# A change to a kernel

A Trainium2 kernel in raw Bass. Each change is traced through the code before it is run; then its result is given, and at the end why.

## The inputs

From the reference program:

~~~python
D_MODEL = 1024
BATCH = 1
SEQ = 512
DEPTH = 1
DEC_BATCH = 1
DEC_SEQ = 1024
PAST_LEN = 128
GRID_W = 64
N_Q_HEADS = 8
N_KV_HEADS = 2
GQA_GROUP = N_Q_HEADS // N_KV_HEADS
HEAD_DIM = 64
ATTN_WIDTH = N_Q_HEADS * HEAD_DIM
KV_WIDTH = N_KV_HEADS * HEAD_DIM
ROPE_THETA = 10000.0
Q_BLOCK = 128
M_HEADS = 4
M_HEAD_DIM = 128
M_WIDTH = M_HEADS * M_HEAD_DIM
M_CHUNK = 64
N_GATE_PRE = 4 * M_HEADS
D_FF = 2816
CONV_W = 3
EPS = 1e-6
IN_SIZES = (ATTN_WIDTH, KV_WIDTH, KV_WIDTH,
            M_WIDTH, M_WIDTH, M_WIDTH, M_WIDTH,
            N_GATE_PRE,
            D_MODEL, D_MODEL)
D_IN = ATTN_WIDTH + 2 * KV_WIDTH + 4 * M_WIDTH + N_GATE_PRE + 2 * D_MODEL
kernel_name = "hybrid_axial_gqa_mlstm_convffn_encoder"
_drawn_inputs = setup_inputs
def setup_inputs(seed: int = 0) -> dict:
    key = jax.random.key(seed)
    ks = jax.random.split(key, 24)
    f32 = jnp.float32
    def w(k, shape, fan_in):
        return jax.random.normal(k, shape, f32) * (fan_in ** -0.5)
    def gain(k, shape):
        return 1.0 + 0.05 * jax.random.normal(k, shape, f32)
    kb = jax.random.split(ks[17], 4)
    fbias = jnp.linspace(3.0, 6.0, M_HEADS, dtype=f32)
    b_if = jnp.concatenate([
        0.1 * jax.random.normal(kb[0], (M_HEADS,), f32),
        fbias + 0.1 * jax.random.normal(kb[1], (M_HEADS,), f32),
        0.1 * jax.random.normal(kb[2], (M_HEADS,), f32),
        fbias + 0.1 * jax.random.normal(kb[3], (M_HEADS,), f32)])
    b_if = jnp.tile(b_if[None], (DEPTH, 1))
    return {
        "x_prompt": jax.random.normal(ks[0], (BATCH, SEQ, D_MODEL), f32),
        "x_sample": jax.random.normal(ks[1], (DEC_BATCH, DEC_SEQ, D_MODEL), f32),
        "norm_mix_pre": gain(ks[2], (DEPTH, D_MODEL)),
        "w_in": w(ks[3], (DEPTH, D_MODEL, D_IN), D_MODEL),
        "b_if": b_if,
        "q_norm": gain(ks[4], (DEPTH, HEAD_DIM)),
        "k_norm": gain(ks[5], (DEPTH, HEAD_DIM)),
        "mlstm_norm": gain(ks[6], (DEPTH, M_WIDTH)),
        "w_attn_o": w(ks[7], (DEPTH, ATTN_WIDTH, D_MODEL), ATTN_WIDTH),
        "w_mlstm_o": w(ks[8], (DEPTH, M_WIDTH, D_MODEL), M_WIDTH),
        "w_out": w(ks[9], (DEPTH, D_MODEL, D_MODEL), D_MODEL),
        "norm_mix_post": gain(ks[10], (DEPTH, D_MODEL)),
        "norm_ffn_pre": gain(ks[11], (DEPTH, D_MODEL)),
        "w_up": w(ks[12], (DEPTH, D_MODEL, 2 * D_FF), D_MODEL),
        "conv_w": w(ks[13], (DEPTH, CONV_W, D_FF), CONV_W),
        "conv_b": 0.01 * jax.random.normal(ks[14], (DEPTH, D_FF), f32),
        "w_down": w(ks[15], (DEPTH, D_FF, D_MODEL), D_FF),
        "norm_ffn_post": gain(ks[16], (DEPTH, D_MODEL)),
    }
def setup_inputs(seed=0):
    import zlib
    import numpy as np
    out = dict(_drawn_inputs(seed))
    spreads = {}
    factors = {'q_norm': 8.0, 'k_norm': 8.0, 'conv_b': 8.0, 'mlstm_norm': 2.683}
    for name, (base, spread) in spreads.items():
        noise = np.random.default_rng([zlib.crc32(name.encode()), seed]).standard_normal(out[name].shape)
        drawn = base * np.exp(spread * noise) if base else spread * noise
        out[name] = __import__('jax').numpy.asarray(drawn.astype(out[name].dtype))
    for name, factor in factors.items():
        out[name] = (out[name] * factor).astype(out[name].dtype)
    return out
~~~

## The kernel

This version passes the check below. Parts that the changes do not touch are left out, as marked.

~~~python
from contextlib import ExitStack
import concourse.bass as bass
from concourse import mybir
F32 = mybir.dt.float32
F32R = mybir.dt.float32r
ACT = mybir.ActivationFunctionType
ALU = mybir.AluOpType
AX_X = mybir.AxisListType.X
P = 128
D = 1024
KD = D // P
SEG_TILES = (4, 8)
NT = sum(SEG_TILES)
TOK = NT * P
CH = 512
NCH = TOK // CH
GRID_W = 64
HEAD = 64
NQ, NKV = 8, 2
QK = (NQ + NKV) * HEAD
QKV = QK + NKV * HEAD
NHEADS_QK = NQ + NKV
MH, MD = 4, 128
# ... lines 24 to 28 left out
COL_M = QKV
COL_O = COL_M + 3 * MW
# ... lines 31 to 36 stand in the diff
    return 2 * i + c, c % 2, i + c // 2
# ... lines 38 to 45 stand in the diff
    return pe.matmul(out, w_hi, x_lo, start=False, stop=last, **kw)
def norm_and_qkv(nc, k, hT_hi, hT_lo):
    with ExitStack() as ctx:
        def sb(name, shape, dt=F32):
            return ctx.enter_context(nc.sbuf_tensor(name, shape, dt))
        used = []
        def sem(name):
            used.append(ctx.enter_context(nc.semaphore(name)))
            return used[-1]
# ... lines 55 to 57 left out
        qk_gain = sb("qk_gain", [P, NHEADS_QK, HEAD])
        cos = sb("cos", [P, NT, HEAD // 2])
        sin = sb("sin", [P, NT, HEAD // 2])
# ... lines 61 to 64 left out
        qk_sq = sb("qk_sq", [P, NHEADS_QK, HEAD])
        v_st = sb("v_st", [P, NKV * HEAD])
        qk_n = sb("qk_n", [P, NHEADS_QK, HEAD])
        rot_a = sb("rot_a", [P, NHEADS_QK, HEAD // 2])
        rot_b = sb("rot_b", [P, NHEADS_QK, HEAD // 2])
        qk_r = sb("qk_r", [P, NHEADS_QK, HEAD])
# ... lines 71 to 78 left out
        w_hi_done, w_split = sem("qkv_w_hi_done"), sem("qkv_w_split")
# ... lines 80 to 82 left out
        h_hi_done, h_lo_done, h_kept = sem("h_hi_done"), sem("h_lo_done"), sem("h_kept")
        qkv_done, qk_squared, qk_summed = sem("qkv_done"), sem("qk_squared"), sem("qk_summed")
# ... lines 85 to 91 stand in the diff
        wv = k.w_in.rearrange("(t p) n -> t p n", p=P)
        def steps(eng, step):
            step(lambda d: ring(0, d), 0)
            with eng.Fori(0, (NT - 4) // 2) as i:
# ... lines 96 to 102 left out
        def _(sp):
# ... lines 104 to 109 left out
            with sp.Fori(0, (NT - 2) // 2) as i:
                for u in range(2):
# ... lines 112 to 114 left out
                    sp.dma_start(x_t[:, b, :], k.x[bass.ds(t * P, P), :]).then_inc(x_in[b], 16)
# ... lines 116 to 175 left out
        def _(dve):
# ... lines 177 to 183 left out
            def scale(t, b, n, first=False):
# ... lines 185 to 191 left out
            def keep_lo(t, b, n):
                dve.wait_ge(h_hi_done, t + 2)
                dve.tensor_tensor(h_lo[b][:, :, :], pT[:, :, :], h_hi[b][:, :, :].bitcast(F32),
                                  ALU.subtract).then_inc(h_lo_done, 1)
            def keep_h(t, b, n):
                dve.wait_ge(h_lo_done, t + 2)
                dve.tensor_copy(hT_hi[:, :, bass.ds(t * P, P)], h_hi[b][:, :, :]).then_inc(h_kept, 1)
                dve.tensor_copy(hT_lo[:, :, bass.ds(t * P, P)], h_lo[b][:, :, :]).then_inc(h_kept, 1)
            def qk_norm(t, b, n):
                dve.wait_ge(qk_squared, t + 2)
                dve.tensor_reduce(qstat[:, 0, :], qk_sq[:, :, :], AX_X, ALU.add).then_inc(qk_summed, 1)
# ... lines 203 to 205 left out
                dve.wait_ge(rot_free, t + 1)
                dve.tensor_tensor(qk_n[:, :, :], pQ[:, b, 0:QK].rearrange("p (h d) -> p h d", d=HEAD),
                                  qstat[:, 2, :].unsqueeze(2).to_broadcast([P, NHEADS_QK, HEAD]),
                                  ALU.mult).then_inc(qk_normed, 1)
                dve.wait_ge(qk_normed, t + 2)
                dve.tensor_tensor(qk_n[:, :, :], qk_n[:, :, :], qk_gain[:, :, :], ALU.mult).then_inc(qk_gained, 1)
            split_w(0)
            dve.wait_ge(gain_in, 17)
            scale(*ring(0, 0), first=True)
            split_w(1)
            scale(*ring(0, 1), first=True)
# ... lines 217 to 221 left out
                split_w(t)
            scale(*ring(0, 2))
# ... lines 224 to 229 stand in the diff
                    keep_lo(*tile(2))
                    keep_h(*tile(2))
                if there(t, 3):
                    scale(*tile(3))
# ... lines 234 to 236 left out
        def _(pool):
            pool.wait_ge(const_in, 16 * (NHEADS_QK + 2) + 1)
            def rotate(t, b, n):
                pairs = qk_n[:, :, :].rearrange("p h (j e) -> p h j e", e=2)
                turned = qk_r[:, :, :].rearrange("p h (j e) -> p h j e", e=2)
                x0, x1 = pairs[:, :, :, 0], pairs[:, :, :, 1]
                def table(a):
                    return a[:, bass.ds(t, 1), :].to_broadcast([P, NHEADS_QK, HEAD // 2])
                pool.wait_ge(qk_gained, t + 2)
                wait_apart(pool, k, qk_rot, 2 * t + 1)
                pool.tensor_tensor(rot_a[:, :, :], x0, table(cos), ALU.mult).then_inc(half_a, 1)
                pool.tensor_tensor(rot_b[:, :, :], x1, table(sin), ALU.mult).then_inc(half_a, 1)
                pool.wait_ge(half_a, 4 * t + 3)
                pool.wait_ge(qk_turned, t + 1)
                pool.tensor_tensor(turned[:, :, :, 0], rot_a[:, :, :], rot_b[:, :, :],
                                   ALU.subtract).then_inc(qk_rot, 1)
                wait_apart(pool, k, qk_rot, 2 * t + 2)
                pool.tensor_tensor(rot_a[:, :, :], x0, table(sin), ALU.mult).then_inc(half_a, 1)
                pool.tensor_tensor(rot_b[:, :, :], x1, table(cos), ALU.mult).then_inc(rot_free, 1)
                pool.wait_ge(rot_free, t + 2)
                pool.tensor_tensor(turned[:, :, :, 1], rot_a[:, :, :], rot_b[:, :, :],
                                   ALU.add).then_inc(qk_rot, 1)
# ... lines 259 to 302 left out
    return used
def input_projection(nc, k, hT_hi, hT_lo):
    with ExitStack() as ctx:
        def sb(name, shape, dt=F32):
            return ctx.enter_context(nc.sbuf_tensor(name, shape, dt))
        used = []
        def sem(name):
            used.append(ctx.enter_context(nc.semaphore(name)))
            return used[-1]
        raw = sb("win_raw", [P, 2, KD, P])
        w_hi = sb("win_hi", [P, 2, KD, P], F32R)
        w_lo = sb("win_lo", [P, 2, KD, P], F32R)
        z_st = sb("z_st", [P, 2, TOK])
# ... lines 316 to 322 stand in the diff
        bias_i, bias_f = sb("bias_i", [R, 1]), sb("bias_f", [R, 1])
        gi, gf = sb("gi", [R, TOK]), sb("gf", [R, TOK])
        t0, t1 = sb("gate_t0", [R, TOK]), sb("gate_t1", [R, TOK])
        ones = sb("gate_ones", [R, TOK])
        cum, top = sb("gate_cum", [R, TOK]), sb("gate_top", [R, TOK])
        pG = ctx.enter_context(nc.psum_tensor("pGate", [P, 2, 8, R], F32))
        zeroed, bias_in, a_step, v_step = sem("bias_zeroed"), sem("bias_in"), sem("gate_act"), sem("gate_dve")
# ... lines 330 to 332 left out
        start_at_one(nc, used)
# ... lines 334 to 337 left out
        runs = [(half, COL_M, 0, ACT.Copy), (half, COL_M + 2 * half * P, 2 * half, ACT.Copy),
# ... lines 339 to 342 left out
        def _(sp):
# ... lines 344 to 347 left out
            sp.wait_ge(zeroed, 3)
# ... lines 349 to 451 left out
        def _(act):
            act.sem_inc(bank_free, 2 * NCH)
            def evacuate(f, b, n, func, dst):
                for c in range(NCH):
                    act.wait_ge(product, NCH * (f + 1) + c + 2)
                    act.activation(dst[:, c * CH:(c + 1) * CH], pZ[:, b, c, :], func).then_inc(bank_free, 1)
            def log_sigmoid_parts():
# ... lines 459 to 465 left out
                act.activation(t1[:, :], t0[:, :], ACT.Exp, scale=-1.0).then_inc(a_step, 1)
                act.wait_ge(a_step, 5)
                act.activation(t0[:, :], t1[:, :], ACT.Ln, bias=k.one[0:R, 0:1]).then_inc(a_step, 1)
            evacuate(*ring(0, 0), ACT.Copy, k.gates)
            done = 0
            for r, (pairs, _, tile0, func) in enumerate(runs):
                if r == 1:
                    log_sigmoid_parts()
                with act.Fori(0, pairs) as i:
                    for u in range(2):
# ... lines 476 to 479 left out
                        act.dma_start(zv[bass.ds(tile0 + 2 * i + u, 1)].rearrange("a p t -> (a p) t"),
                                      z_st[:, b, :]).then_inc(z_out[b], 16)
                done += 2 * pairs
# ... lines 483 to 485 left out
            for bank, n0, n1 in halves:
                for d in range(2):
# ... lines 488 to 493 stand in the diff
            return ctx.enter_context(nc.sbuf_tensor(name, shape, dt))
        used = []
        def sem(name):
# ... lines 497 to 503 stand in the diff
        k_hi = sb("k_hi", [P, TOK], F32R)
        k_lo = [sb(f"k_lo{h}", [P, TOK], F32R) for h in range(2)]
        v_both = sb("v_both", [P, NT, 2 * H2], F32R)
        v_high = sb("v_high", [P, NT, 2 * H2], F32R)
        probs = sb("probs", [P, 2, 8 * P])
        pT_hi = sb("pT_hi", [P, 2, 8, CH], F32R)
        pT_lo = sb("pT_lo", [P, 2, 8, CH], F32R)
        o_parts = sb("o_parts", [H2, 2, 2, CH])
        small = sb("att_small", [P, 8])
# ... lines 513 to 520 stand in the diff
        o_copied, o_added = sem("o_copied"), sem("o_added")
        start_at_one(nc, used)
        block = ctx.enter_context(nc.Block())
        GROUPS = [(h, c) for h in range(2) for c in range(NCH)]
        UNITS = [(h, c, qb) for h, c in GROUPS for qb in range(CH // P)]
        KT = {c: SEG_OF_CHUNK[c][1] - SEG_OF_CHUNK[c][0] for c in range(NCH)}
        NU, NG = len(UNITS), len(GROUPS)
# ... lines 528 to 552 stand in the diff
            pool.wait_ge(zeroed, 2)
            pool.memset(k_lo[1][0:H2, :].bitcast(F32), 0.0).then_inc(zeroed, 1)
# ... lines 555 to 576 stand in the diff
                act.wait_ge(maxed, n * NU + u + 2)
                act.wait_ge(turned, (n * NQD + (quads_before[u - 1] if u >= 2 else 0)) + 1)
                act.activation(probs[:, b, 0:KT[c] * P], pS[:, b, 0:KT[c] * P], ACT.Exp, scale=-1.0,
                               bias=small[:, 2 + b:3 + b], accum_out=small[:, 4 + b:5 + b]).then_inc(exped, 1)
            def keep_hi(n, u):
                h, c, qb = UNITS[u]
                g = u // 4
                for q in range(KT[c] // 4):
                    at = quads_before[u] + q
                    act.wait_ge(turned, n * NQD + at + 2)
                    act.wait_ge(weighed, n * NG + max(g - 1, 0) + 1)
                    act.activation(pT_hi[:, g % 2, 4 * q:4 * q + 4, qb * P:(qb + 1) * P], pT[:, at % 2, :, :],
                                   ACT.Copy).then_inc(hi_done, 1)
            def keep_o(n, g):
                act.wait_ge(weighed, n * NG + g + 2)
# ... lines 592 to 602 stand in the diff
                    keep_hi(n, u - 1)
                    if u + 1 < NU:
                        exp(n, u + 1)
                    if u % 4 == 1 and u > 8:
                        keep_o(n, u // 4 - 2)
# ... lines 608 to 625 stand in the diff
                dve.wait_ge(scored, n * NU + u + 2)
                dve.wait_ge(exped, n * NU + max(u - 1, 0) + 1)
                dve.tensor_reduce(small[:, 2 + b:3 + b], pS[:, b, 0:KT[c] * P], AX_X, ALU.min).then_inc(maxed, 1)
            def invert(n, u):
                b = u % 2
                dve.wait_ge(exped, n * NU + u + 2)
                dve.wait_ge(normed, n * NU + max(u - 1, 0) + 1)
                dve.reciprocal(small[:, 6 + b:7 + b], small[:, 4 + b:5 + b]).then_inc(inverted, 1)
            def normalise(n, u):
                b = u % 2
                h, c, qb = UNITS[u]
                dve.wait_ge(inverted, n * NU + u + 2)
                dve.tensor_scalar(probs[:, b, 0:KT[c] * P], probs[:, b, 0:KT[c] * P], small[:, 6 + b:7 + b],
                                  None, ALU.mult).then_inc(normed, 1)
            def keep_lo(n, u):
                h, c, qb = UNITS[u]
                g = u // 4
                for q in range(KT[c] // 4):
                    at = quads_before[u] + q
                    dve.wait_ge(hi_done, n * NQD + at + 2)
# ... lines 646 to 657 stand in the diff
                        row_max(n, u + 1)
                    invert(n, u)
                    normalise(n, u)
# ... lines 661 to 674 stand in the diff
                    out = pS[:, b, s * CH:(s + 1) * CH]
                    pe.matmul(out, q_stack[h][:, q0:q0 + P], k_hi[:, keys], start=True, stop=False)
                    last = pe.matmul(out, q_stack[h][:, q0:q0 + P], k_lo[h][:, keys], start=False, stop=True)
                last.then_inc(scored, 1)
            def turn(n, u):
                h, c, qb = UNITS[u]
                pe.wait_ge(normed, n * NU + u + 2)
                for q in range(KT[c] // 4):
                    at = quads_before[u] + q
                    pe.wait_ge(lo_done, n * NQD + max(at - 1, 0) + 1)
                    for i in range(4):
# ... lines 686 to 694 stand in the diff
                for i in range(quarter * KT[c] // 4, (quarter + 1) * KT[c] // 4):
                    pe.matmul(pO[:, g % 2, :], v_both[:, t0 + i, :], pT_hi[:, g % 2, i, :],
                              start=(i == 0), stop=False)
                    last = pe.matmul(pO[:, g % 2, :], v_high[:, t0 + i, :], pT_lo[:, g % 2, i, :],
# ... lines 699 to 719 stand in the diff
            return ctx.enter_context(nc.sbuf_tensor(name, shape, dt))
        used = []
        def sem(name):
            used.append(ctx.enter_context(nc.semaphore(name)))
            return used[-1]
        RING, MRING = 3, 4
        q_raw, k_raw, v_raw = sb("mq_raw", [P, TOK]), sb("mk_raw", [P, TOK]), sb("mv_raw", [P, TOK])
        negA = sb("negA_rows", [P, 2, TOK])
        negA_m = sb("negA_masked", [P, MRING, P])
        q_hi, q_lo = sb("mq_hi", [P, TOK], F32R), sb("mq_lo", [P, TOK], F32R)
        k_hi, k_lo = sb("mk_hi", [P, TOK], F32R), sb("mk_lo", [P, TOK], F32R)
# ... lines 731 to 738 left out
        part = sb("h_part", [P, 2, 4, MD])
# ... lines 740 to 746 left out
            return [sem(f"{name}{c}") for c in range(NCH)]
        head_in, hi_qk, split = by_chunk("head_in"), by_chunk("m_hi"), by_chunk("m_split")
# ... lines 749 to 755 stand in the diff
        start_at_one(nc, used)
        block = ctx.enter_context(nc.Block())
        STEPS = [(c, i) for c in range(NCH) for i in range(*SEG_OF_CHUNK[c])]
        ITEMS = []
        for s, (c, i) in enumerate(STEPS):
# ... lines 761 to 766 left out
        first_item = [min(m for m, x in enumerate(ITEMS) if x[0] == s) for s in range(NS)] + [NI]
        last_of_chunk = [max(m for m, x in enumerate(ITEMS) if STEPS[x[0]][0] == c) for c in range(NCH)]
        DIAG = [m for m, x in enumerate(ITEMS) if x[4] is not None]
        ND = len(DIAG)
        masked_by_chunk = [sum(1 for m in DIAG if m <= last_of_chunk[c]) for c in range(NCH)]
        first_of_chunk = [0] + [x + 1 for x in last_of_chunk[:-1]]
        PREP = [first_item[first_item.index(first_of_chunk[1]) + 4], 2, 5]
        prep_step = [max(s for s in range(NS) if first_item[s] <= PREP[c]) for c in range(NCH)]
        def cut(c):
            return slice(c * CH, (c + 1) * CH)
        def heads(eng, head):
            with eng.Fori(0, MH - 1) as n:
# ... lines 779 to 808 left out
        def _(pool):
            pool.memset(ones[:, :].bitcast(F32), 1.0).then_inc(fixed, 1)
            with pool.Fori(0, MH) as n:
                for j, m in enumerate(DIAG):
                    s, d, _, _, b = ITEMS[m]
                    t0 = (4 * STEPS[s][0] + b) * P
                    if m == first_of_chunk[STEPS[s][0]]:
                        pool.wait_ge(head_in[STEPS[s][0]], 80 * (n + 1) + 1)
                    wait_apart(pool, k, decayed, (NI * n + (DIAG[j - MRING] + 1 if j >= MRING else 0)) + 1)
                    pool.tensor_tensor(negA_m[:, j % MRING, :], negA[:, d, t0:t0 + P], k.mask[:, d, :],
                                       ALU.add).then_inc(masked, 1)
            pool.wait_ge(fixed, 2)
        @block.scalar
        def _(act):
            def prepare(n, c):
                act.wait_ge(head_in[c], 80 * (n + 1) + 1)
                if not isinstance(n, int) or n:
                    act.wait_ge(weighed, NI * (n - 1) + (last_of_chunk[0] + 1 if c == 0 else NI) + 1)
                act.activation(k_hi[:, cut(c)], k_raw[:, cut(c)], ACT.Copy, scale=MD ** -0.5).then_inc(hi_qk[c], 1)
                act.activation(q_hi[:, cut(c)], q_raw[:, cut(c)], ACT.Copy).then_inc(hi_qk[c], 1)
                act.wait_ge(v_turned[c], n + 2)
                act.activation(v_hi[:, 4 * c:4 * c + 4, :], pV[:, 0, :, :], ACT.Copy).then_inc(v_hi_done[c], 1)
            def head(n, last):
                def decays(m):
                    s, d, b0, b1, diag = ITEMS[m]
# ... lines 834 to 846 stand in the diff
                        last = act.activation(decay[:, m % RING, diag * P:(diag + 1) * P], negA_m[:, j % MRING, :],
                                              ACT.Exp, bias=bias)
# ... lines 849 to 853 left out
                def keep_hi(m):
                    s, d, b0, b1, _ = ITEMS[m]
                    act.wait_ge(multiplied, NI * n + m + 2)
                    act.wait_ge(weighed, NI * n + max(m - RING + 1, 0) + 1)
                    act.activation(w_hi[:, m % RING, b0 * P:b1 * P], w_all[:, m % RING, b0 * P:b1 * P],
                                   ACT.Copy).then_inc(hi_done, 1)
                decays(0)
                for m in range(NI):
# ... lines 862 to 865 left out
                    for c in range(NCH):
                        if m == min(last_of_chunk[c] + 1, NI - 1):
                            act.wait_ge(weighed, NI * n + last_of_chunk[c] + 2)
                            act.wait_ge(h_turned, NCH * n + c + 1)
                            act.activation(num[:, 0, :], pN[:, 0, :], ACT.Copy).then_inc(copied_f, 1)
# ... lines 871 to 873 left out
        def _(dve):
# ... lines 875 to 890 left out
            def head(n, last):
# ... lines 892 to 925 left out
                def divide(c):
# ... lines 927 to 930 left out
                    for d in range(2):
                        dve.tensor_tensor(part[:, d, :, :], pV[:, d, :, :],
                                          floor_c[:, 2, d, :].unsqueeze(2).to_broadcast([P, 4, MD]),
                                          ALU.mult).then_inc(scaled, 1)
                    dve.wait_ge(scaled, 2 * at + 3)
                    dve.tensor_tensor(k.h_sum[:, 4 * c:4 * c + 4, bass.ds(n, 1), :]
                                      .rearrange("p t a d -> p t (a d)"),
                                      part[:, 0, :, :], part[:, 1, :, :], ALU.add).then_inc(added, 1)
# ... lines 939 to 952 left out
        @block.tensor
        def _(pe):
# ... lines 955 to 964 stand in the diff
                    t = 4 * c + a
                    last = pe.transpose(pV[:, 0, a, :], v_raw[:, t * P:(t + 1) * P], k.ident[:, :])
                last.then_inc(v_turned[c], 1)
            def head(n, last_head):
                def scores(s):
                    c, i = STEPS[s]
                    if s == 0 or STEPS[s - 1][0] != c:
                        for part in (0,) if c == 0 else (1, 2):
                            pe.wait_ge(split[part], 2 * (n + 1) + 1)
                    pe.wait_ge(multiplied, (NI * n + (first_item[s - 1] if s >= 2 else 0)) + 1)
                    mm3(pe, pS[:, s % 2, :], k_hi[:, i * P:(i + 1) * P], k_lo[:, i * P:(i + 1) * P],
                        q_hi[:, c * CH:(c + 1) * CH], q_lo[:, c * CH:(c + 1) * CH], True, True).then_inc(scored, 1)
                def weigh(m, begun):
                    s, d, b0, b1, _ = ITEMS[m]
                    c, i = STEPS[s]
                    pe.wait_ge(lo_done, NI * n + m + 2)
                    if m == first_of_chunk[c]:
                        for part in (0,) if c == 0 else (1, 2):
                            pe.wait_ge(v_split[part], n + 2)
                    if d not in begun:
                        pe.wait_ge(copied_b if d else copied_f, NCH * n + c + 1)
                        pe.wait_ge(den_picked, 2 * (NCH * n + c) + 1)
                    cols = slice(b0 * P, b1 * P)
                    hi, lo = w_hi[:, m % RING, cols], w_lo[:, m % RING, cols]
                    first = d not in begun
                    begun.add(d)
                    free = dict(skip_group_check=True)
                    pe.matmul(pN[:, d, cols], v_hi[:, i, :], hi, start=first, stop=False, **free)
                    pe.matmul(pN[:, d, cols], v_hi[:, i, :], lo, start=False, stop=False, **free)
                    pe.matmul(pN[:, d, cols], v_lo[:, i, :], hi, start=False, stop=True, **free)
                    pe.matmul(pD[:, d, cols], ones[:, :], hi, start=first, stop=False, **free)
                    pe.matmul(pD[:, d, cols], ones[:, :], lo, start=False, stop=True, **free).then_inc(weighed, 1)
# ... lines 997 to 1027 left out
def mlstm_norm(nc, k):
    with ExitStack() as ctx:
        def sb(name, shape, dt=F32):
            return ctx.enter_context(nc.sbuf_tensor(name, shape, dt))
        def sem(name):
            return ctx.enter_context(nc.semaphore(name))
# ... lines 1034 to 1041 left out
        squared, summed, rooted, inverted = sem("n_squared"), sem("n_summed"), sem("n_rooted"), sem("n_inverted")
# ... lines 1043 to 1081 left out
        def _(dve):
# ... lines 1083 to 1087 left out
            def scale(h):
# ... lines 1089 to 1132 left out
def merge(nc, k):
    with ExitStack() as ctx:
        def sb(name, shape, dt=F32):
            return ctx.enter_context(nc.sbuf_tensor(name, shape, dt))
        used = []
        def sem(name):
            used.append(ctx.enter_context(nc.semaphore(name)))
            return used[-1]
# ... lines 1141 to 1149 left out
        hi_done, split = sem("wbo_hi_done"), sem("wbo_split")
        product, mixed, added, slot_free = sem("b_product"), sem("mixed"), sem("m_added2"), sem("wbo_slots")
# ... lines 1152 to 1239 left out
def out_projection(nc, k, h2_hi, h2_lo):
    with ExitStack() as ctx:
        def sb(name, shape, dt=F32):
            return ctx.enter_context(nc.sbuf_tensor(name, shape, dt))
        used = []
        def sem(name):
            used.append(ctx.enter_context(nc.semaphore(name)))
            return used[-1]
# ... lines 1248 to 1260 left out
        w_in, w_hi_done, w_split = [sem(f"wo_in{b}") for b in range(4)], sem("wo_hi_done"), sem("wo_split")
        hi_done, split, product = sem("o_hi_done"), sem("o_split"), sem("o_product")
# ... lines 1263 to 1325 left out
        def _(dve):
# ... lines 1327 to 1334 left out
            def split_m(t, b, n, first=False):
# ... lines 1336 to 1338 left out
                rows = raw[:, b, :].rearrange("p (a t) -> p a t", t=P)
# ... lines 1340 to 1411 left out
def ffn(nc, k, h2_hi, h2_lo, y_sum):
    with ExitStack() as ctx:
        def sb(name, shape, dt=F32):
            return ctx.enter_context(nc.sbuf_tensor(name, shape, dt))
        used = []
        def sem(name):
            used.append(ctx.enter_context(nc.semaphore(name)))
            return used[-1]
# ... lines 1420 to 1437 left out
        conv_s, gelu_done, act_f32, act_h, act_l, summed = (sem("conv_steps"), sem("gelu_done"), sem("act_f32"),
# ... lines 1439 to 1610 left out
def final_norm(nc, k, y_sum):
    with ExitStack() as ctx:
        def sb(name, shape, dt=F32):
            return ctx.enter_context(nc.sbuf_tensor(name, shape, dt))
        used = []
        def sem(name):
            used.append(ctx.enter_context(nc.semaphore(name)))
            return used[-1]
# ... lines 1619 to 1683 left out
def clear(nc, semaphores):
    with nc.Block() as block:
        @block.gpsimd
        def _(pool):
            for s in semaphores:
                pool.sem_clear(s)
# ... lines 1690 to 1706 left out
def encoder_block(nc, x, norm_mix_pre, w_in, b_if, q_norm, k_norm, mlstm_norm_w, w_attn_o, w_mlstm_o, w_out,
# ... lines 1708 to 1715 left out
    k.v = scratch("v_scratch", (TOK, NKV * HEAD))
    k.qkT = scratch("qkT_scratch", (QK, TOK))
# ... lines 1718 to 1720 left out
    with ExitStack() as ctx:
        def sb(stack, name, shape, dt=F32):
            return stack.enter_context(nc.sbuf_tensor(name, shape, dt))
# ... lines 1724 to 1728 left out
        with ExitStack() as mix:
            k.a_col = sb(mix, "a_col", [P, 2, NT, MH])
            k.floor = sb(mix, "floor", [P, 2, NT, MH])
            with ExitStack() as proj:
                k.gates = sb(proj, "gates", [P, TOK])
# ... lines 1734 to 1740 stand in the diff
            mlstm(nc, k)
            k.b_hi, k.b_lo = (sb(mix, f"branch_{s}", [P, 2 * MW // P, TOK], F32R) for s in ("hi", "lo"))
# ... lines 1743 to 1750 left out
def rotary_tables():
    import numpy as np
    pairs = HEAD // 4
    freq = np.float32(10000.0) ** (-np.arange(pairs, dtype=np.float32) / np.float32(pairs))
# ... lines 1755 to 1757 left out
    table = angle.reshape(NT, P, HEAD // 2).transpose(1, 0, 2)
# ... lines 1759 to 1761 left out
def kernel(**inputs):
# ... lines 1763 to 1776 left out
    args.append(nc.dram_tensor("out_y", (TOK, D), F32, kind="ExternalOutput").ap())
# ... lines 1778 to 1781 left out
~~~

## The check

Each version is built for the chip and then run in the instruction-level simulator with its race detector on. The run must end, and the outputs must be finite and agree with the reference within bounds. A version can fail by a data race, a semaphore race, a deadlock, NaN or inf, wrong values, a read of memory that it has not written, or a refusal by the build. The simulator fills memory that was never written with NaN and refuses most reads of bytes that still belong to an earlier tile.

## Change 1, to the kernel above

~~~diff
--- before.py
+++ after.py
@@ -31,6 +31,7 @@
 COL_GATE = COL_O + MW
 N_GATE = 4 * MH
 COL_GA = COL_GATE + N_GATE
+Q_SCALE = -HEAD ** -0.5
 NEG = -1.0e30
 SEG_OF_CHUNK = [(0, 4), (4, 12), (4, 12)]
 def ring(i, c):
@@ -38,8 +39,6 @@
 def wait_apart(eng, k, semaphore, value):
     eng.wait_ge(semaphore, value)
     eng.sem_inc(k.waits_apart, 1)
-def unit(ap):
-    return ap.rearrange("p a n -> p (a n)")
 def mm3(pe, out, w_hi, w_lo, x_hi, x_lo, first, last, **kw):
     pe.matmul(out, w_hi, x_hi, start=first, stop=False, **kw)
     pe.matmul(out, w_lo, x_hi, start=False, stop=False, **kw)
@@ -85,7 +84,7 @@
         qk_rooted, qk_rs, qk_normed, v_copied = sem("qk_rooted"), sem("qk_rs"), sem("qk_normed"), sem("v_copied")
         qk_gained, half_b, half_a, qk_rot = sem("qk_gained"), sem("half_b"), sem("half_a"), sem("qk_rot")
         qk_turned, qkT_copied, v_out, qkT_out = sem("qk_turned"), sem("qkT_copied"), sem("v_out"), sem("qkT_out")
-        rot_free = sem("rot_free")
+        rot_free, gain_scaled = sem("rot_free"), sem("q_gain_scaled")
         raw = k.gates[:, :].rearrange("p (b n) -> p b n", n=QKV)
         start_at_one(nc, used)
         block = ctx.enter_context(nc.Block())
@@ -224,6 +223,8 @@
             keep_h(*ring(0, 0))
             keep_h(*ring(0, 1))
             dve.wait_ge(const_in, 16 * (NHEADS_QK + 2) + 1)
+            dve.tensor_scalar(qk_gain[:, 0:NQ, :], qk_gain[:, 0:NQ, :], Q_SCALE, None, ALU.mult).then_inc(gain_scaled, 1)
+            dve.wait_ge(gain_scaled, 2)
             def step(tile, t):
                 qk_norm(*tile(0))
                 if there(t, 2):
@@ -316,7 +317,7 @@
         pZ = ctx.enter_context(nc.psum_tensor("pZ", [P, 2, NCH, CH], F32))
         w_in = [sem(f"win_in{b}") for b in range(2)]
         gate_placed, hi_done, lo_done = sem("gate_placed"), sem("win_hi_done"), sem("win_lo_done")
-        product, copied = sem("z_product"), sem("z_copied")
+        product = sem("z_product")
         raw_free, bank_free = sem("raw_free"), sem("bank_free")
         z_out = [sem(f"z_out{b}") for b in range(2)]
         R = 64
@@ -488,6 +489,7 @@
                     act.activation(k.floor[:, d, n0:n1, :], pG[:, bank, 0:n1 - n0, 32 * d:32 * d + MH],
                                    ACT.Exp).then_inc(a_step, 1)
             act.wait_ge(a_step, 10)
+    return used
 def attention(nc, k):
     with ExitStack() as ctx:
         def sb(name, shape, dt=F32):
@@ -497,7 +499,6 @@
             used.append(ctx.enter_context(nc.semaphore(name)))
             return used[-1]
         H2 = HEAD
-        Q_SCALE = -HEAD ** -0.5
         q_raw, k_raw = sb("q_raw", [P, TOK]), sb("k_raw", [P, TOK])
         v_raw = sb("v_raw", [P, NT, H2])
         q_stack = [sb(f"q_stack{h}", [P, TOK], F32R) for h in range(2)]
@@ -513,8 +514,10 @@
         pS = ctx.enter_context(nc.psum_tensor("pS", [P, 2, 8 * P], F32))
         pT = ctx.enter_context(nc.psum_tensor("pAT", [P, 2, 4, P], F32))
         pO = ctx.enter_context(nc.psum_tensor("pO", [P, 2, CH], F32))
-        zeroed, kv_in, q_in = sem("att_zeroed"), sem("kv_in"), sem("q_in")
-        kv_hi, kv_split, q_hi, q_split = sem("kv_hi"), sem("kv_split"), sem("q_hi"), sem("q_split")
+        zeroed, k_in, v_in, q_in = sem("att_zeroed"), sem("k_in"), sem("v_in"), sem("q_in")
+        k_hi_done, v_hi_done = sem("k_hi_done"), sem("v_hi_done")
+        k_split, v_split = [sem(f"k_split{h}") for h in range(2)], sem("v_split")
+        q_hi, q_split = [sem(f"q_hi{h}") for h in range(2)], [sem(f"q_split{h}") for h in range(2)]
         scored, maxed, exped = sem("scored"), sem("maxed"), sem("exped")
         inverted, normed, turned = sem("inverted"), sem("normed"), sem("turned")
         hi_done, lo_done, weighed = sem("pT_hi_done"), sem("pT_lo_done"), sem("weighed")
@@ -528,25 +531,37 @@
         quads = [(u, q) for u, (h, c, qb) in enumerate(UNITS) for q in range(KT[c] // 4)]
         NQD = len(quads)
         quads_before = [sum(1 for x in quads if x[0] < u) for u in range(NU + 1)]
+        def q_low(eng, h):
+            top, low = slice(h * H2, (h + 1) * H2), slice((1 - h) * H2, (2 - h) * H2)
+            eng.tensor_tensor(q_stack[h][low, :], q_raw[top, :], q_stack[h][top, :].bitcast(F32),
+                              ALU.subtract).then_inc(q_split[h], 1)
         def pairs(eng, body, per_kv=None):
             with eng.Fori(0, NKV) as g:
                 if per_kv:
                     per_kv(g)
                 with eng.Fori(0, 2) as j:
-                    body(2 * g + j)
+                    body(2 * g + j, g)
         @block.sync
         def _(sp):
-            def load_kv(g):
-                wait_apart(sp, k, kv_split, 4 * g + 1)
+            def load_k(g):
+                for h in range(2):
+                    wait_apart(sp, k, k_split[h], g + 1)
                 for half in range(2):
                     sp.dma_start(k_raw[half * H2:(half + 1) * H2, :],
-                                 k.qkT[bass.ds(NQ * HEAD + g * H2, H2), :]).then_inc(kv_in, 16)
+                                 k.qkT[bass.ds(NQ * HEAD + g * H2, H2), :]).then_inc(k_in, 16)
+            def load_q(n, g):
+                for h in range(2):
+                    wait_apart(sp, k, q_split[h], n + 1)
+                sp.dma_start(q_raw[:, :], k.qkT[bass.ds(n * P, P), :]).then_inc(q_in, 16)
+            def load_v(g):
+                wait_apart(sp, k, v_split, 2 * g + 1)
                 sp.dma_start(v_raw[:, :, :], k.v[:, bass.ds(g * H2, H2)].rearrange("(t p) d -> p t d", p=P))\
-                  .then_inc(kv_in, 16)
-            def load_q(n):
-                wait_apart(sp, k, q_split, 2 * n + 1)
-                sp.dma_start(q_raw[:, :], k.qkT[bass.ds(n * P, P), :]).then_inc(q_in, 16)
-            pairs(sp, load_q, load_kv)
+                  .then_inc(v_in, 16)
+            with sp.Fori(0, NKV) as g:
+                load_k(g)
+                load_q(2 * g, g)
+                load_v(g)
+                load_q(2 * g + 1, g)
         @block.gpsimd
         def _(pool):
             pool.memset(k_lo[0][H2:P, :].bitcast(F32), 0.0).then_inc(zeroed, 1)
@@ -555,22 +570,43 @@
             pool.wait_ge(zeroed, 3)
             pool.memset(v_high[:, :, H2:2 * H2].bitcast(F32), 0.0).then_inc(zeroed, 1)
             pool.wait_ge(zeroed, 4)
-            def pair(n):
-                for g, (h, c) in enumerate(GROUPS):
-                    wait_apart(pool, k, o_copied, 2 * (n * NG + g) + 3)
+            def split_kv(g):
+                wait_apart(pool, k, v_hi_done, g + 2)
+                wait_apart(pool, k, o_added, 2 * NG * g + 1)
+                pool.tensor_copy(v_high[:, :, 0:H2], v_both[:, :, 0:H2]).then_inc(v_split, 1)
+                pool.tensor_tensor(v_both[:, :, H2:2 * H2], v_raw[:, :, :], v_both[:, :, 0:H2].bitcast(F32),
+                                   ALU.subtract).then_inc(v_split, 1)
+                wait_apart(pool, k, k_hi_done, g + 2)
+                wait_apart(pool, k, v_split, 2 * g + 3)
+                pool.tensor_tensor(k_lo[1][H2:P, :], k_raw[H2:P, :], k_hi[H2:P, :].bitcast(F32),
+                                   ALU.subtract).then_inc(k_split[1], 1)
+            def pair(n, g):
+                wait_apart(pool, k, k_split[1], g + 2)
+                wait_apart(pool, k, o_added, n * NG + 1)
+                wait_apart(pool, k, q_hi[1], n + 2)
+                q_low(pool, 1)
+                wait_apart(pool, k, q_split[1], n + 2)
+                for group, (h, c) in enumerate(GROUPS):
+                    wait_apart(pool, k, o_copied, 2 * (n * NG + group) + 3)
                     pool.tensor_tensor(k.a_T[h * H2:(h + 1) * H2, bass.ds(n, 1), c * CH:(c + 1) * CH]
-                                       .rearrange("p a t -> p (a t)"), o_parts[:, g % 2, 0, :],
-                                       o_parts[:, g % 2, 1, :], ALU.add).then_inc(o_added, 1)
-            pairs(pool, pair)
+                                       .rearrange("p a t -> p (a t)"), o_parts[:, group % 2, 0, :],
+                                       o_parts[:, group % 2, 1, :], ALU.add).then_inc(o_added, 1)
+            pairs(pool, pair, split_kv)
             pool.wait_ge(o_added, 4 * NG + 1)
         @block.scalar
         def _(act):
-            def split_kv(g):
-                act.wait_ge(kv_in, 48 * (g + 1) + 1)
+            def keep_k_hi(g):
+                act.wait_ge(k_in, 32 * (g + 1) + 1)
                 act.wait_ge(weighed, 2 * NG * g + 1)
-                act.activation(k_hi[:, :], k_raw[:, :], ACT.Copy).then_inc(kv_hi, 1)
-                act.activation(v_both[:, :, 0:H2], v_raw[:, :, :], ACT.Copy).then_inc(kv_hi, 1)
-                act.activation(v_high[:, :, 0:H2], v_raw[:, :, :], ACT.Copy).then_inc(kv_hi, 1)
+                act.activation(k_hi[:, :], k_raw[:, :], ACT.Copy).then_inc(k_hi_done, 1)
+            def keep_v_hi(g):
+                act.wait_ge(v_in, 16 * (g + 1) + 1)
+                act.activation(v_both[:, :, 0:H2], v_raw[:, :, :], ACT.Copy).then_inc(v_hi_done, 1)
+            def keep_q_hi(n, h):
+                rows = slice(h * H2, (h + 1) * H2)
+                act.wait_ge(q_in, 16 * (n + 1) + 1)
+                act.wait_ge(weighed, n * NG + 1)
+                act.activation(q_stack[h][rows, :], q_raw[rows, :], ACT.Copy).then_inc(q_hi[h], 1)
             def exp(n, u):
                 h, c, qb = UNITS[u]
                 b = u % 2
@@ -592,11 +628,9 @@
                 act.wait_ge(o_added, n * NG + max(g - 1, 0) + 1)
                 act.activation(o_parts[:, g % 2, 0, :], pO[0:H2, g % 2, :], ACT.Copy).then_inc(o_copied, 1)
                 act.activation(o_parts[:, g % 2, 1, :], pO[H2:P, g % 2, :], ACT.Copy).then_inc(o_copied, 1)
-            def pair(n):
-                act.wait_ge(q_in, 16 * (n + 1) + 1)
-                act.wait_ge(weighed, n * NG + 1)
-                act.activation(q_stack[0][0:H2, :], q_raw[0:H2, :], ACT.Copy, scale=Q_SCALE).then_inc(q_hi, 1)
-                act.activation(q_stack[1][H2:P, :], q_raw[H2:P, :], ACT.Copy, scale=Q_SCALE).then_inc(q_hi, 1)
+            def pair(n, g):
+                for h in range(2):
+                    keep_q_hi(n, h)
                 exp(n, 0)
                 exp(n, 1)
                 for u in range(1, NU):
@@ -608,18 +642,20 @@
                 keep_hi(n, NU - 1)
                 keep_o(n, NG - 2)
                 keep_o(n, NG - 1)
-            pairs(act, pair, split_kv)
+            def kv_hi(g):
+                keep_k_hi(g)
+                keep_v_hi(g)
+            pairs(act, pair, kv_hi)
         @block.vector
         def _(dve):
             dve.wait_ge(zeroed, 4)
-            def split_kv(g):
-                dve.wait_ge(kv_hi, 3 * g + 4)
+            def split_k(g):
+                dve.wait_ge(k_hi_done, g + 2)
                 dve.tensor_tensor(k_lo[0][0:H2, :], k_raw[0:H2, :], k_hi[0:H2, :].bitcast(F32),
-                                  ALU.subtract).then_inc(kv_split, 1)
-                dve.tensor_tensor(k_lo[1][H2:P, :], k_raw[H2:P, :], k_hi[H2:P, :].bitcast(F32),
-                                  ALU.subtract).then_inc(kv_split, 1)
-                dve.tensor_tensor(v_both[:, :, H2:2 * H2], v_raw[:, :, :], v_both[:, :, 0:H2].bitcast(F32),
-                                  ALU.subtract).then_inc(kv_split, 2)
+                                  ALU.subtract).then_inc(k_split[0], 1)
+            def split_q(n, h):
+                dve.wait_ge(q_hi[h], n + 2)
+                q_low(dve, h)
             def row_max(n, u):
                 h, c, qb = UNITS[u]
                 b = u % 2
@@ -646,12 +682,8 @@
                     dve.tensor_tensor(pT_lo[:, g % 2, 4 * q:4 * q + 4, qb * P:(qb + 1) * P], pT[:, at % 2, :, :],
                                       pT_hi[:, g % 2, 4 * q:4 * q + 4, qb * P:(qb + 1) * P].bitcast(F32),
                                       ALU.subtract).then_inc(lo_done, 1)
-            def pair(n):
-                dve.wait_ge(q_hi, 2 * (n + 1) + 1)
-                for h, (top, low) in enumerate(((slice(0, H2), slice(H2, P)), (slice(H2, P), slice(0, H2)))):
-                    dve.scalar_tensor_tensor(out=q_stack[h][low, :], in0=q_raw[top, :], scalar=Q_SCALE,
-                                             in1=q_stack[h][top, :].bitcast(F32), op0=ALU.mult,
-                                             op1=ALU.subtract).then_inc(q_split, 1)
+            def pair(n, g):
+                split_q(n, 0)
                 row_max(n, 0)
                 for u in range(NU):
                     if u + 1 < NU:
@@ -661,14 +693,17 @@
                     if u:
                         keep_lo(n, u - 1)
                 keep_lo(n, NU - 1)
-            pairs(dve, pair, split_kv)
+            pairs(dve, pair, split_k)
         @block.tensor
         def _(pe):
-            def scores(n, u):
+            def scores(n, u, kv):
                 h, c, qb = UNITS[u]
                 b = u % 2
                 k0 = SEG_OF_CHUNK[c][0] * P
                 q0 = c * CH + qb * P
+                if u % (NU // 2) == 0:
+                    pe.wait_ge(q_split[h], n + 2)
+                    pe.wait_ge(k_split[h], kv + 2)
                 pe.wait_ge(exped, n * NU + max(u - 1, 0) + 1)
                 for s in range(KT[c] * P // CH):
                     keys = slice(k0 + s * CH, k0 + (s + 1) * CH)
@@ -686,9 +721,11 @@
                         kt = 4 * q + i
                         last = pe.transpose(pT[:, at % 2, i, :], probs[:, u % 2, kt * P:(kt + 1) * P], k.ident[:, :])
                     last.then_inc(turned, 1)
-            def weigh(n, g, quarter):
+            def weigh(n, g, quarter, kv):
                 h, c = GROUPS[g]
                 t0 = SEG_OF_CHUNK[c][0]
+                if g == 0 and quarter == 0:
+                    pe.wait_ge(v_split, 2 * kv + 3)
                 if quarter == 0:
                     pe.wait_ge(lo_done, n * NQD + quads_before[4 * g + 4] + 1)
                     pe.wait_ge(o_copied, 2 * (n * NG + max(g - 1, 0)) + 1)
@@ -699,21 +736,18 @@
                                      start=False, stop=(i == KT[c] - 1))
                 if quarter == 3:
                     last.then_inc(weighed, 1)
-            def wait_kv(g):
-                wait_apart(pe, k, kv_split, 4 * g + 4 + 1)
-            def pair(n):
-                pe.wait_ge(q_split, 2 * (n + 1) + 1)
-                scores(n, 0)
-                scores(n, 1)
+            def pair(n, kv):
+                scores(n, 0, kv)
+                scores(n, 1, kv)
                 for u in range(NU):
                     if u + 2 < NU:
-                        scores(n, u + 2)
+                        scores(n, u + 2, kv)
                     turn(n, u)
                     if u >= 4:
-                        weigh(n, u // 4 - 1, u % 4)
+                        weigh(n, u // 4 - 1, u % 4, kv)
                 for quarter in range(4):
-                    weigh(n, NG - 1, quarter)
-            pairs(pe, pair, wait_kv)
+                    weigh(n, NG - 1, quarter, kv)
+            pairs(pe, pair)
 def mlstm(nc, k):
     with ExitStack() as ctx:
         def sb(name, shape, dt=F32):
@@ -749,7 +783,7 @@
         v_turned, v_hi_done, v_split = by_chunk("v_turned"), by_chunk("v_hi_done"), by_chunk("v_split")
         a_ready = by_chunk("a_ready")
         scored, decayed, multiplied = sem("m_scored"), sem("decayed"), sem("multiplied")
-        hi_done, lo_done, weighed, summed = sem("w_hi_done"), sem("w_lo_done"), sem("m_weighed"), sem("m_summed")
+        hi_done, lo_done, weighed = sem("w_hi_done"), sem("w_lo_done"), sem("m_weighed")
         copied_f, copied_b, steps = sem("copied_f"), sem("copied_b"), sem("m_steps")
         den_picked, h_turned = sem("den_picked_s"), sem("h_turned")
         scaled, added = sem("m_scaled"), sem("m_added")
@@ -834,13 +868,10 @@
                     c, i = STEPS[s]
                     act.wait_ge(multiplied, NI * n + max(m - RING + 1, 0) + 1)
                     bias = a_head[:, d, i:i + 1]
-                    if m == first_of_chunk[c] and c < 2:
-                        act.wait_ge(a_ready[c], n + 2)
+                    if m == first_of_chunk[c]:
+                        for part in (0,) if c == 0 else (1, 2):
+                            act.wait_ge(a_ready[part], n + 2)
                         act.wait_ge(head_in[c], 80 * (n + 1) + 1)
-                        if c == 1:
-                            act.wait_ge(a_ready[2], n + 2)
-                    if m == first_of_chunk[c] and c == 2:
-                        act.wait_ge(head_in[2], 80 * (n + 1) + 1)
                     if diag is not None:
                         j = DIAG.index(m)
                         act.wait_ge(masked, ND * n + j + 2)
@@ -955,10 +986,8 @@
             pe.wait_ge(fixed, 2)
             def prepare(n, c):
                 pe.wait_ge(head_in[c], 80 * (n + 1) + 1)
-                if c == 2:
-                    pe.wait_ge(v_split[1], n + 2)
-                elif c == 1:
-                    pe.wait_ge(v_split[0], n + 2)
+                if c:
+                    pe.wait_ge(v_split[c - 1], n + 2)
                 if not isinstance(n, int) or n:
                     pe.wait_ge(scaled, 2 * NCH * (n - 1) + (2 if c == 0 else 2 * NCH) + 1)
                 for a in range(4):
@@ -1734,7 +1763,7 @@
                 with ExitStack() as first:
                     hT_hi, hT_lo = (sb(first, f"hT_{s}", [P, KD, TOK], F32R) for s in ("hi", "lo"))
                     clear(nc, norm_and_qkv(nc, k, hT_hi, hT_lo))
-                    input_projection(nc, k, hT_hi, hT_lo)
+                    clear(nc, input_projection(nc, k, hT_hi, hT_lo))
             k.a_T = sb(mix, "a_T", [P, MW // P, TOK])
             attention(nc, k)
             k.h_sum = sb(mix, "h_sum", [P, NT, MH, MD])
~~~

### Trace

1. Hunks in order.
- `Q_SCALE` becomes global and `unit` goes.
- `norm_and_qkv`: new `gain_scaled`, with an in-place scale of `qk_gain[:, 0:NQ, :]`.
- `input_projection`: `copied` goes, and `used` is returned.
- `attention`: the K/V/Q semaphores are split, per head for `k_split`, `q_hi` and `q_split`.
- SP loads are regrouped. Pool takes the V low part, `k_lo[1]` and the low half of `q_stack[1]`.
- ACT loses the `v_high` copy and the query scale. DVE keeps `k_lo[0]` and `q_stack[0]`. PE waits move into `scores` and `weigh`.
- `mlstm`: `summed` goes; the waits in `decays` and `prepare` are rewritten.
- The driver clears the semaphores of `input_projection`.

2. Gain scale. `Q_SCALE = -HEAD ** -0.5` is -(64^-0.5) = -0.125. Is `qk_gain` loaded before the scale? `dve.wait_ge(const_in, 16 * (NHEADS_QK + 2) + 1)` waits for 193 = 1 + 12·16, all the constant transfers. The scale raises `gain_scaled` from 1 to 2, and `dve.wait_ge(gain_scaled, 2)` precedes any `qk_norm`, so the same-engine read-after-write that the Trainium skill (VectorE: DVE Perf Modes) warns about is covered. Input and output coincide exactly; there is no shifted overlap. `gain_scaled` is made before `start_at_one` and lies in `used`.

3. Is the scale applied once? The gain multiplies after the RMS statistic, and rotation is linear, so stored queries carry -0.125. Heads 8 and 9 (K) are outside 0:NQ. ACT's `scale=Q_SCALE` and DVE's `scalar=Q_SCALE` are both gone. A power of two leaves the high/low split unchanged. The row minimum with `scale=-1.0` still matches the sign.

4. SP loads, with semaphores starting at 1.
- g=0: `k_split[h]` ≥ 1, 32 onto `k_in`; q(0) needs `q_split` ≥ 1; v needs `v_split` ≥ 1; q(1) needs both `q_split` ≥ 2.
- g=1: both `k_split` ≥ 2; q(2) `q_split` ≥ 3; v `v_split` ≥ 3; q(3) ≥ 4.

Can `k_raw` be overwritten under a reader? Its readers are ACT's `k_hi` copy, DVE's `k_lo[0]` and Pool's `k_lo[1]`. The last two raise `k_split[0]` and `k_split[1]`, and both follow `k_hi_done`. `q_raw` is read by ACT, then by DVE (rows 0:64) and Pool (rows 64:128), each raising its own `q_split`. `v_raw` is read by ACT and by Pool's subtract; 3 needs both V increments.

5. Mixed DMA counts. `k_in` takes two DMAs, and ACT waits 33, then 65. The g=1 DMAs are issued only after both `k_split` reach 2, which follows the 33 wait, so no partial completions of a later pair can fill it. `q_in` at 17, 33, 49, 65 and `v_in` at 17, 33 have one DMA in flight each. That meets the warning on DMAs sharing a semaphore (DMA: Bandwidth & Descriptors).

6. ACT overwrites. `keep_k_hi(1)` waits `weighed` ≥ 2·6·1+1 = 13, twelve groups finished. `keep_v_hi` has no such wait; could it overwrite `v_both` under PE? It follows on ACT after the 13 wait was met, so PE has finished. Pool's read of `v_both[:, :, 0:H2]` was before PE's `v_split` ≥ 3, itself before `weighed`. `keep_q_hi(n, h)` waits `weighed` ≥ 6n+1. PE waited on `q_split[0]` and `q_split[1]` in that pair, so the low-half readers of the top rows are done too.

7. Pool `split_kv(g)`. It waits `v_hi_done` ≥ g+2 and `o_added` ≥ 12g+1. `v_high[:, :, 0:H2]` is copied from the already rounded `v_both`, the same values as before. The second instruction writes `v_both[:, :, H2:2*H2]`, disjoint from what the first reads and writes. `k_lo[1][H2:P]` follows `k_hi_done` ≥ g+2, and all its operands are on partitions 64:128. Old PE readers are finished, because `k_hi_done` follows ACT's `weighed` wait. No PSUM operand is on Pool.

8. `q_low(pool, 1)`: `top` = 64:128, `low` = 0:64. Inputs are `q_raw[64:128]` and `q_stack[1][64:128]`, output `q_stack[1][0:64]`. Is a partition shift possible there? The skill's account of Pool cores does not say how an input starting at another partition is handled. The unchanged add on Pool writes `k.a_T[64:128]` from `o_parts` on 0:64 for h=1, so the engine and simulator accept and compute this form in a version that passes. The bytes come from ACT's `q_hi[1]` ≥ n+2, which Pool waits for. DVE's h=0 form has both inputs on 0:64, starting in one quadrant.

9. PE. `NU` = 24, so `u % 12 == 0` fires at u=0 (h=0) and u=12 (h=1); `UNITS` is ordered by h. For n=0: `q_split[0]` ≥ 2 and `k_split[0]` ≥ 2, then index 1 at u=12. For n=2, kv=1: 4 and 3. For n=3: 5 and 3. `k_hi` from ACT reaches PE through DVE's `k_hi_done` wait. The zero half of `k_lo[0]` reaches it because DVE waited `zeroed` ≥ 4. The zero half of `k_lo[1]` comes through Pool's own waits before its `k_split[1]`. `weigh` at g=0, quarter 0 waits `v_split` ≥ 2kv+3 (3, 5), which covers `v_both` and `v_high` with its zeroed half.

10. Deadlock?
- First trip: ACT does `k_hi`, waits v (SP needs nothing further), writes `q_hi`. DVE splits k and q. PE scores u=0, 1.
- Pool finishes V, K and Q before its first add, none needing PE at n=0. PE stops at u=12 only until Pool's `q_low`.
- At n=1 Pool reaches `q_low` after six adds, fed by ACT's `keep_o` calls, all issued before ACT's pair 1. `keep_o(n, 5)` waits `o_added` ≥ 6n+5, four adds of that pair, already fed.
- g=1: ACT's 13 wait needs only PE's pair 1. `v_in` at 33 needs SP past q(2), which needs `q_split` ≥ 3 from pair 1. No cycle.

11. Semaphore races: after the starting 1, `q_split[0]` and `k_split[0]` are raised only by DVE, `q_split[1]`, `k_split[1]` and `v_split` only by Pool. Each next increment follows PE's wait through `weighed`, and SP's through the load it then issues. The new names carry distinct strings: `v_split` against `v_split0`.

12. `mlstm`. For c=1 the same three waits stand in another order. For c=2, two already met waits are added, on `a_ready[1]` and `a_ready[2]`. `v_split[c - 1]` equals the old two branches.

13. Clear. `used` is returned after the `with`, and Pool clears in a later Block, as after `norm_and_qkv`. Could a `z_out` completion still be pending? The closing waits fall in lines left out (483 to 485 among them), so this stays unseen; `mlstm` needs the stored data without a printed wait on it. Uses of `unit`, `copied` or `summed` in omitted lines are likewise unseen; none is printed.

14. The riskiest new access is Pool's write of `q_stack[1][0:64]` against PE's score reads. It is closed by `pe.wait_ge(q_split[h], n + 2)` on one side and ACT's `weighed` wait behind `q_hi[1]` on the other. No fault was found in the printed lines. The forecast is a pass, with the unseen end of `input_projection` as the main doubt.

Verdict before the run: it passes the check (chance of passing: 83 in 100).

### Result

The version passed the check.

## Why change 1 passed

A near version was refused by the build:

~~~text
ValueError: I-3277: Engine Pool is invalid for TensorScalarPtr instruction. Must be DVE. A scalar_tensor_tensor runs only on the Vector engine (DVE), and the compiler refuses the program. Use nc.vector.scalar_tensor_tensor
  line 594, in _: pairs(pool, pair, split_kv)
  line 543, in pairs: body(2 * g + j, g)
  line 587, in pair: q_low(pool, 1)
  line 535, in q_low: eng.scalar_tensor_tensor(out=q_stack[h][low, :], in0=q_raw[top, :], scalar=Q_SCALE,
~~~

From that version to this one (the hunks that bear on the fault; 8 others are left out):

~~~diff
--- before.py
+++ after.py
@@ -32,4 +32,5 @@
 N_GATE = 4 * MH
 COL_GA = COL_GATE + N_GATE
+Q_SCALE = -HEAD ** -0.5
 NEG = -1.0e30
 SEG_OF_CHUNK = [(0, 4), (4, 12), (4, 12)]
@@ -225,4 +224,6 @@
             keep_h(*ring(0, 1))
             dve.wait_ge(const_in, 16 * (NHEADS_QK + 2) + 1)
+            dve.tensor_scalar(qk_gain[:, 0:NQ, :], qk_gain[:, 0:NQ, :], Q_SCALE, None, ALU.mult).then_inc(gain_scaled, 1)
+            dve.wait_ge(gain_scaled, 2)
             def step(tile, t):
                 qk_norm(*tile(0))
@@ -498,5 +500,4 @@
             return used[-1]
         H2 = HEAD
-        Q_SCALE = -HEAD ** -0.5
         q_raw, k_raw = sb("q_raw", [P, TOK]), sb("k_raw", [P, TOK])
         v_raw = sb("v_raw", [P, NT, H2])
@@ -533,7 +534,6 @@
         def q_low(eng, h):
             top, low = slice(h * H2, (h + 1) * H2), slice((1 - h) * H2, (2 - h) * H2)
-            eng.scalar_tensor_tensor(out=q_stack[h][low, :], in0=q_raw[top, :], scalar=Q_SCALE,
-                                     in1=q_stack[h][top, :].bitcast(F32), op0=ALU.mult,
-                                     op1=ALU.subtract).then_inc(q_split[h], 1)
+            eng.tensor_tensor(q_stack[h][low, :], q_raw[top, :], q_stack[h][top, :].bitcast(F32),
+                              ALU.subtract).then_inc(q_split[h], 1)
         def pairs(eng, body, per_kv=None):
             with eng.Fori(0, NKV) as g:
@@ -607,5 +607,5 @@
                 act.wait_ge(q_in, 16 * (n + 1) + 1)
                 act.wait_ge(weighed, n * NG + 1)
-                act.activation(q_stack[h][rows, :], q_raw[rows, :], ACT.Copy, scale=Q_SCALE).then_inc(q_hi[h], 1)
+                act.activation(q_stack[h][rows, :], q_raw[rows, :], ACT.Copy).then_inc(q_hi[h], 1)
             def exp(n, u):
                 h, c, qb = UNITS[u]
~~~

The version moves the low half of `q_stack[1]` from the Vector engine to Pool through `q_low(pool, 1)`. The easiest place to break was the instruction used there. The near version wrote `eng.scalar_tensor_tensor(out=q_stack[h][low, :], in0=q_raw[top, :], scalar=Q_SCALE, ...)` inside the shared helper, and the build refused it on the Pool call: "A scalar_tensor_tensor runs only on the Vector engine (DVE)". That rule comes from the message.

Here the helper is `eng.tensor_tensor(q_stack[h][low, :], q_raw[top, :], q_stack[h][top, :].bitcast(F32), ALU.subtract)`, which Pool may run. It has no scalar, so the factor must already be in `q_raw`. That is done by `dve.tensor_scalar(qk_gain[:, 0:NQ, :], qk_gain[:, 0:NQ, :], Q_SCALE, None, ALU.mult)`, after all constants have arrived and before the first `qk_norm`, with `dve.wait_ge(gain_scaled, 2)` behind it. ACT accordingly drops `scale=Q_SCALE` from its copy. The factor is -0.125, a power of two in magnitude, and the rotation is linear, so queries are scaled once and the high/low split keeps its precision.

Order is kept by `wait_apart(pool, k, q_hi[1], n + 2)` before the subtract and `pe.wait_ge(q_split[h], n + 2)` after it.

On a chip. No chip run of this version is shown, and a pass in the simulator leaves that open.

The trace in hindsight. The forecast was right. Steps 2, 3 and 8 decide it: the scale is applied once, before use, and the Pool subtract is legal. Step 8 closed legality by the existing `k.a_T` add on Pool; it did not name the real danger, a scalar form of the instruction there.

Step 12 is true in "the same three waits stand in another order". For c=1 the old order was `a_ready[1]`, `head_in[1]`, `a_ready[2]`; the new one is `a_ready[1]`, `a_ready[2]`, `head_in[1]`. That is another order, so the words hold. 

Step 13 left the closing waits of `input_projection` and uses of the removed names in omitted lines open; the pass settles both for the check.

To carry over. When work moves from the Vector engine to Pool, check that each instruction form exists there; if a fused scale must be dropped, check that the factor is applied exactly once upstream, before the first reader.
